# A change to a kernel

A Trainium2 kernel in Tile. Each change is traced through the code before it is run; then its result is given, and at the end why.

## The inputs

From the reference program:

~~~python
D_MODEL = 1024
BATCH = 1
SEQ = 256
DEPTH = 1
DEC_BATCH = 8
DEC_SEQ = 4
PAST_LEN = 2048
PAGE_SIZE = 128
D_CONV = D_MODEL // 2
CONV_WIDTH = 31
D_SSM = D_MODEL // 2
SSM_GROUP = 16
SSM_GROUPS = D_SSM // SSM_GROUP
SSM_STATE = 64
N_EXPERTS = 32
TOP_K = 4
D_FF = D_MODEL
SWIGLU_LIMIT = 7.0
SWIGLU_ALPHA = 1.702
DT_MIN = 1e-3
DT_MAX = 1e-1
LN_EPS = 1e-5
DN_ALPHA = (2 * DEPTH) ** 0.25
DN_BETA = (8 * DEPTH) ** -0.25
IN_COLS = 2 * D_CONV + D_SSM + 2 * D_MODEL
kernel_name = "gated_conv_s5_moe_decoder_step"
_first_inputs = setup_inputs
_narrow_inputs = setup_inputs
~~~

## The kernel

This version passes the check below. Parts that the changes do not touch are left out, as marked.

~~~python
import concourse.bass as bass
from concourse import mybir
F32 = mybir.dt.float32
I32 = mybir.dt.int32
U32 = mybir.dt.uint32
BF16 = mybir.dt.bfloat16
F32R = mybir.dt.float32r
AF = mybir.ActivationFunctionType
ALU = mybir.AluOpType
PSUM = bass.MemoryType.PSUM
P = 128
LEAD, KEEP = 2, 4
ON = {"B00": "V", "B01": "V", "B20": "V", "B21": "V", "B31": "V", "C10": "V", "C11": "V", "C20": "V", "C21": "V", "C30":
      "V", "C31": "V", "C40": "V", "C41": "V", "H2": "G", "L11": "V", "M0": "G", "M1": "G", "M2": "G", "R00": "V", "R01": "G",
      "R11": "G", "R21": "G", "R31": "G", "T00": "V", "T01": "A", "T02": "V", "T03": "A", "T10": "V", "T11": "A", "T20": "V",
      "T21": "A", "T30": "V", "T32": "V", "U01": "A", "U02": "V", "U03": "V", "U11": "A", "U12": "V", "U22": "V", "U23": "V",
      "U30": "G", "U32": "V", "W0": "V", "W2": "V", "W4": "V", "a0": "G", "a2": "G", "b01": "V", "b02": "V", "b03": "V", "b11":
      "V", "b20": "V", "b21": "V", "b22": "V", "b23": "V", "b30": "G", "b32": "G", "b33": "V", "g2": "G", "l2": "G", "l5": "G",
      "l6": "G", "m5": "V", "m7": "V", "n31": "G", "n33": "G", "n51": "G", "o0": "V", "o2": "V", "o3": "V", "o6": "V", "o7": "V",
      "p2": "G", "p6": "G", "pw4": "V", "q10": "G", "q11": "G", "q12": "G", "q15": "G", "q2": "G", "q5": "G", "q9": "G", "s1":
      "G", "sg2": "G", "sv0": "G", "x0": "V", "x1": "V", "x2": "V", "x3": "V", "y00": "A", "y10": "A", "y12": "A", "y21": "V",
      "y22": "A", "y31": "V", "z0": "V", "z1": "V", "z2": "V", "z3": "V", "z4": "V", "z6": "V"}
ORDER = """C3 w0 C2 C0 W0 C1 s0 s1 w1 W1 s2 w2 W2 s3 U0 g0 U1 U3 U2 w3 m t C4 a0 D3 W3 S0 r m D1 S1 S2 L0 D1 R0 L1 R1 m m g1 R2 a1 T m
R3 g2 D2 a2 g3 y0 a3 A1 y1 D1 F D1 A1 D8 x2 D2 m D3 x1 A1 m A2 D3 m D1 q8 e D1 A1 D1 A1 q11 A1 y2 D2 m A1 X1 D1 A1 D1 y3 D1
m q4 A1 q10 A1 D1 G0 X2 A1 q14 D1 A1 G1 A1 q9 G2 A1 q12 D1 A1 m D1 m x0 D2 A1 q15 A1 D3 A1 D2 q6 m D1 m D1 A1 D1 A1 D1 q7 D2
A1 D1 b0 q13 q2 A1 D1 A1 q0 A2 D1 G3 D1 m A1 D3 q1 D1 x3 q5 i D1 X3 A1 q3 m D1 m D1 o0 A1 D1 A1 m X0 o1 E M b1 n0 b2 o2 o3
b3 n1 n2 o4 I h0 n3 o5 n4 o6 o7 p0 p1 p2 h1 p3 p4 p5 p6 p7 p8 p9 k""".split()
MED = {"hh0": 0, "mg0": 0, "hh1": 1, "mg1": 1, "cb": 2, "mgh0": 2, "cs": 3, "mgh1": 3, "bb": 4, "H0": 4, "ge": 4, "sq": 4,
       "vh": 4, "xsq0": 4, "H1": 5, "yh": 5, "xa0": 5, "zs": 6, "rs": 6, "xa1": 6, "U": 7, "sv2": 7,
       "xsq1": 7, "b1m": 2, "v": 8, "hm0": 8, "scr": 7, "r4": 9, "yx": 9, "hm1": 9}
SBUF = 212 * 1024 - 4352
MAGIC = 12582912.0
TWO_PI = 6.283185
ALPHA = 2.0 ** 0.25
EPS = 1e-5
ENG = mybir.EngineType
# ... lines 37 to 42 stand in the diff
        self.nc, self.base, self.size, self.n = nc, nc.sbuf_top, size, 0
    def at(self, off, shape, dt, name):
        self.n += 1
        return self.nc.alloc_sbuf_tensor_at(f"{name}.{self.n}", list(shape), dt, offset=self.base + off)[:]
class Region:
    def __init__(self, mem, lo, hi):
        self.mem, self.lo, self.hi, self.tags = mem, lo, hi, {}
    def take(self, size):
        o = self.lo
        self.lo += -(-size // 32) * 32
        assert self.lo <= self.hi, (self.lo, self.hi)
        return o
    def reserve(self, tag, size, bufs=1):
        if tag not in self.tags:
            self.tags[tag] = [self.take(size) for _ in range(bufs)]
        return self.tags[tag]
    def tile(self, shape, dt, name, tag=None, bufs=1):
        size = 2 if dt == BF16 else 4
        for n in shape[1:]:
            size *= n
        o = self.reserve(tag or name, size, bufs)
        o.append(o.pop(0))
        return self.mem.at(o[-1], shape, dt, name)
class Slots:
    def __init__(self, mem, offs, words):
        self.mem, self.ready, self.words, self.held = mem, list(offs), words, {}
    def get(self, name, at=0):
        assert self.ready and name not in self.held, (name, list(self.held))
        self.held[name] = self.ready.pop(self.ready.index(at) if at else 0)
        return self.view(name, name)
    def view(self, name, new, lo=0, n=None):
# ... lines 74 to 82 stand in the diff
    def tr(name):
        return psum(name, 3, "tr")
    def small(shape, name, dt=F32, r=fp):
        return r.tile(shape, dt, name)
    o = fp.take(2240)
    early, late = (Region(fp.mem, o, o + 2240) for _ in range(2))
    def med(name, shape=(4, 288), low=None):
        n = 1
        for d in shape:
            n *= d
        t = (ms.view(name, low) if low else ms.get(name, mo[MED[name]]))[:, 0:n]
# ... lines 94 to 96 left out
    def part(name, new, i, n):
        return ms.view(name, f"{new}{i}", 288 * n * i, 288 * n).rearrange("p (a b) -> p a b", a=n)
    def h512(name):
        return fp.tile([P, 512], F32, tag="sg", bufs=2, name=name)
    def split(x, hi, lo, e=nc.vector):
        nc.scalar.copy(hi.bitcast(F32R), x)
        e.tensor_tensor(lo.bitcast(F32R), x, hi, op=ALU.subtract)
    def on(key, least="V"):
        return {"V": V, "G": g, "A": nc.scalar}[ON.get(key, least)]
    def cp(key, out, in_, least="A"):
        e = on(key, least)
        (e.copy if e is nc.scalar else e.tensor_copy)(out, in_)
    def wsplit(name, x, half, k, e):
        hi = fp.tile([P, 1024], F32, tag="hi", bufs=3, name=f"{name}h{half}")
        lo = wr.view(name, f"{name}l{half}", 1024 * half, 1024)
        split(x[:, 1024 * half:1024 * half + 1024], hi, lo, e)
        return [y.rearrange("p (k n) -> p k n", k=k) for y in (hi, lo)]
# ... lines 114 to 123 left out
    def tp(out, in_):
# ... lines 125 to 128 left out
    V = nc.vector
# ... lines 130 to 149 left out
    for nm, w in (("b_ada", 48), ("b_in", 28), ("b_dw", 4), ("conv_ln_g", 4), ("conv_ln_b", 4), ("b_pw", 8),
                  ("b_sv", 8), ("b_sg", 8), ("b_out", 8), ("ln1_g", 8), ("ln1_b", 8)):
# ... lines 152 to 191 left out
    V.tensor_scalar(kq, th, 0.15915494309189535, MAGIC, op0=ALU.mult, op1=ALU.add)
    V.tensor_scalar(kq, kq, MAGIC, None, op0=ALU.subtract)
# ... lines 194 to 196 left out
    V.tensor_scalar(ut, th, 0.15915494309189535, None, op0=ALU.mult)
    def frac(x, tmp):
        V.tensor_scalar(tmp, x, MAGIC, None, op0=ALU.add)
        V.tensor_scalar(tmp, tmp, MAGIC, None, op0=ALU.subtract)
# ... lines 201 to 232 left out
    tt(fr, fr, den.unsqueeze(1).to_broadcast([P, 2, 16]), op=ALU.mult)
# ... lines 234 to 255 left out
    G = ((slice(0, 64), slice(0, 16)), (slice(64, 128), slice(16, 32)))
# ... lines 257 to 269 left out
    tab = small([P, 2048], "tab")
# ... lines 271 to 276 left out
    nc.scalar.activation(tab, tab, AF.Sin, scale=TWO_PI)
# ... lines 278 to 282 left out
    W = [slot(f"W{i}").rearrange("p (a q) -> p a q", a=16) for i in range(2)]
# ... lines 284 to 306 left out
            on(f"C{k}{i}", "G").tensor_tensor(cld[i][:, :, k - 1], s4[:, i, o], s4[:, i, o + 1], op=ALU.subtract)
# ... lines 308 to 314 left out
        for nm in ORDER:
# ... lines 316 to 331 left out
    for nm in ORDER:
# ... lines 333 to 353 left out
        for _ in range(n):
# ... lines 355 to 394 left out
    def proj(nm, x=hx, ps=None, ks=None):
        ps = ps or psum(f"z{nm}")
        h, l, _ = ws[nm]
# ... lines 398 to 411 left out
    X = {}
    def st_s(j):
        ps = proj(f"s{j}")
# ... lines 415 to 438 left out
    def st_a(j):
        pa, sg = proj(f"a{j}"), X["sg"]
# ... lines 441 to 469 left out
        for _ in range(n):
            next(taps["D"], None)
    def st_A(n):
        for _ in range(n):
# ... lines 474 to 481 left out
        on(f"x{i}", "G").tensor_tensor(t, c, w, op=ALU.mult)
# ... lines 483 to 487 left out
    def gt(j):
# ... lines 489 to 493 left out
        ps = proj(f"q{j}")
        nc.scalar.activation(gt(j), ps, AF.Sigmoid, bias=vcol("b_in", 12 + j))
# ... lines 496 to 502 left out
    def st_S(n):
# ... lines 504 to 509 left out
        S = []
# ... lines 511 to 527 left out
    after = (slice(1, 64), slice(0, 63)), (slice(72, 73), slice(63, 64))
# ... lines 529 to 547 left out
                    on(f"R2{i}", "V" if i else "G").tensor_tensor(H[i][:, :, o], wv[:, 0, :, m], csn[:, i, :, m], op=ALU.mult)
# ... lines 549 to 583 left out
        ps, T, dg = psum("T"), X["T"], X["dg"]
# ... lines 585 to 604 left out
        ps = psum(f"y{r}")[:, 0:288].rearrange("p (j n) -> p j n", j=4)
# ... lines 606 to 636 left out
        h, l, _ = ws[f"{nm}{j - j % 2}"]
        c = slice(j % 2 * P, j % 2 * P + P)
        ps = psum(f"{nm}{j}")
# ... lines 640 to 649 left out
    lga = cst["lga"]
    def st_M(_):
        g1c, a2, b2 = md[1][:, 0:8], md[2][:, 0:8], md[1][:, 8:16]
        X.update(g1c=g1c, a2=a2, b2=b2)
# ... lines 654 to 664 left out
    def st_o(j):
# ... lines 666 to 671 left out
        pg = proj4("sg", j, X["ys"])
        sg = h512(f"sgs{j}")[:, 0:288]
        nc.scalar.activation(sg, pg, AF.Sigmoid, bias=vcol("b_sg", j))
        on(f"z{j}", "G").tensor_tensor(sg, sg, gt(8 + j), op=ALU.mult)
        pv = proj4("sv", j, X["ys"])
        V.scalar_tensor_tensor(mg(j), pv, vcol("b_sv", j), sg, op0=ALU.add, op1=ALU.mult)
        if j == 7:
            ms.free("yx", "yh")
    def st_E(_):
        st_D(100)
        st_A(100)
        fp.tags["hi"].insert(0, min(fp.tags["tap"]))
        ms.free("cb", "cs")
        X["on512"] = small([P, P], "on512", r=late2)
        g.memset(X["on512"], 1.0 / 512.0)
        g.tensor_tensor(v[0][:, :, 256:288].rearrange("p j (s i) -> p j s i", i=4), vs,
                        vcols("b_dw", 4).unsqueeze(2).unsqueeze(3).to_broadcast([P, 4, 8, 4]), op=ALU.add)
    def st_b(i):
        if i == 0:
            X["bs"] = slot("b1s")[0:32]
            nc.sync.dma_start(X["bs"], A["b1"][0])
        bs, bm = X["bs"], h512(f"bm{i}")[0:32, 0:256].bitcast(BF16)
        c = slice(512 * i, 512 * i + 512)
        for n, o in enumerate((b1h[0:32, c], bm)):
            cp(f"b{i}{n}", o, bs[:, c])
            if n:
                cp(f"b{i}2", b1h[32:64, c], bs[:, c])
            on(f"B{i}{n}", "G").tensor_tensor(bs[:, c], bs[:, c], o, op=ALU.subtract)
        cp(f"b{i}3", b1h[64:96, c], bs[:, c])
        if i == 3:
            wr.free("b1s")
    M = (P, P, 32)
    lgt = small([P, 3, 32], "lgt", r=late)
    lgb = small([P, 3, 32], "lgb", r=late)
    def st_i(_):
        wrt = X["wrt"] = small([P, 8, 32], "wrt", r=late2)
        q.dma_start(wrt, A["w_router"][0].rearrange("(k p) e -> p k e", p=P))
        X["brt"] = small([P, 32], "brt", r=late)
        q.dma_start(X["brt"], A["b_router"].to_broadcast([P, 32]))
        X["tri"] = small([P, P], "tri", r=late2)
# ... lines 712 to 717 stand in the diff
        X["bb"] = [b2[:, :, 0:1].to_broadcast([P, 8, P]), small([P, 8, 32], "b2s", r=late2)]
        g.tensor_copy(X["bb"][1].rearrange("p k (s i) -> p k s i", i=4), b2[:, :, 1:9].unsqueeze(3).to_broadcast([P, 8, 8, 4]))
        g.tensor_tensor(X["wrp"], X["wrt"], a2[:, :, 0:1].to_broadcast([P, 8, 32]), op=ALU.mult)
    def st_h(i):
        m = M[i + 1]
        for h in range(2):
            ps = psum(f"h2b{i}_{h}")
            for k in range(4):
                nc.tensor.matmul(ps[0:m, k * P:k * P + P], X["bb"][i][:, 4 * h + k], ident, start=True, stop=True)
            nc.scalar.copy(X["h2b"][0:m, i, 512 * h:512 * h + 512], ps[0:m])
        ps = psum(f"lgb{i}")
# ... lines 729 to 732 left out
    def st_n(i):
        if i == 0:
# ... lines 735 to 737 left out
            for c in (slice(0, 2), slice(2, 4)):
                tt(v[0][:, c], v[0][:, c], pmn[:, 0:288].unsqueeze(1).to_broadcast([P, 2, 288]), op=ALU.subtract)
            X["sq"] = med("sq")
            nc.scalar.activation(X["sq"], v[0], AF.Square)
        elif i == 1:
# ... lines 743 to 745 left out
            ms.free("sq")
            rs = X["rs"] = med("rs", (1, 288))[:, 0]
            nc.scalar.activation(rs, pvr[:, 0:288], AF.Sqrt, bias=cst["eps"])
        elif i == 2:
            V.reciprocal(X["rs"], X["rs"])
            X["sv2"] = med("sv2")
            for h in range(2):
                c = slice(2 * h, 2 * h + 2)
                on(f"n2{h}").tensor_tensor(v[0][:, c], v[0][:, c], X["rs"].unsqueeze(1).to_broadcast([P, 2, 288]), op=ALU.mult)
            ms.free("rs")
        elif i == 3:
# ... lines 757 to 771 left out
        ps = tr("g2")
# ... lines 773 to 776 left out
    def st_p(j):
        if j == 0:
            X["mgh"] = [med(f"mgh{i}") for i in range(2)]
            X["mgl"] = [part(f"mg{i // 4}", f"mgl{i // 4}", i % 4, 1)[:, 0] for i in range(8)]
            xa = X["xa"] = [med(f"xa{i}") for i in range(2)]
# ... lines 782 to 798 left out
    for nm in ORDER:
        do[nm[0]](int(nm[1:] or 0))
        pump()
    xa, wrt, wrp, brt, tri, h2b, g1c, a2, mgh, mgl = (X[n] for n in (
# ... lines 803 to 809 left out
    first = [psum(f"zo{j}") for j in range(3)]
# ... lines 811 to 814 left out
        ps = first[j][:, 0:288] if j < 3 else proj(f"o{j}", mp)
# ... lines 816 to 850 left out
    ps = psum("lgv")
# ... lines 852 to 855 left out
    nc.scalar.activation(rsc[:, 0:2], ps[:, 96:98], AF.Sqrt, bias=cst["eps"])
    nc.scalar.activation(rsc[0:32, 2:3], ps[0:32, 98:99], AF.Sqrt, bias=cst["eps"][0:32])
    V.reciprocal(rsc, rsc)
    for t in range(3):
        V.scalar_tensor_tensor(lgt[0:M[t], t], ps[0:M[t], 32 * t:32 * t + 32], rsc[0:M[t], t:t + 1], lgb[0:M[t], t], op0=ALU.mult, op1=ALU.add)
    for j in range(8):
        y, z = hm[j // 4][:, j % 4, 0:256], xa[j // 4][:, j % 4, 0:256]
# ... lines 863 to 866 left out
    def to_rows(t, h):
        ps, m = psum(f"th{t}_{h}"), M[t]
        for i in range(4):
            tp(ps[0:m, i * P:i * P + P], hm[h][:, i, t * P:t * P + m])
        c = slice(512 * h, 512 * h + 512)
        V.scalar_tensor_tensor(h2[0:m, t, c], ps[0:m], rsc[0:m, t:t + 1], h2b[0:m, t // 2, c], op0=ALU.mult, op1=ALU.add)
    tv8 = small([P, 3, 8], "tv8", r=late)
    ti8 = small([P, 3, 8], "ti8", U32, late)
# ... lines 875 to 879 left out
    oh = h512("oh")[:, 0:384].rearrange("p (t e k) -> p t e k", t=3, k=4)
    msk = small([P, 3, 32], "msk", r=late)
    tt(oh, iotaj[:, 0:32].unsqueeze(1).unsqueeze(3).to_broadcast([P, 3, 32, 4]),
       tf8[:, :, 0:4].unsqueeze(2).to_broadcast([P, 3, 32, 4]), op=ALU.is_equal)
    V.tensor_reduce(msk, oh, axis=mybir.AxisListType.X, op=ALU.add)
    for rr in (slice(32, 64), slice(64, 128)):
        V.memset(msk[rr, 2], 0.0)
    ps = tr("pos")[:, 0:96].rearrange("p (t e) -> p t e", t=3)
    to_rows(0, 0)
    to_rows(1, 0)
    to_rows(0, 1)
    nc.tensor.matmul(ps, tri, msk, start=True, stop=False)
    nc.tensor.matmul(ps[:, 1:3], ones[:, 0:1].to_broadcast([P, P]), msk[:, 0:1].to_broadcast([P, 2, 32]), start=False, stop=False)
    nc.tensor.matmul(ps[:, 2], ones[:, 0:1].to_broadcast([P, P]), msk[:, 1], start=False, stop=True)
    V.tensor_copy(cnt[32:33], ps[32:33, 2])
    V.scalar_tensor_tensor(posm, ps, 1.0, msk, op0=ALU.add, op1=ALU.mult)
# ... lines 896 to 901 stand in the diff
    nc.scalar.activation(rsc[32:64, 2:3], ones[32:64, 0:1], AF.Sigmoid)
    sm = small([P, 3, 1], "sm", r=late)
    V.tensor_reduce(sm, ex, axis=mybir.AxisListType.X, op=ALU.add)
    V.reciprocal(sm, sm)
    tt(ex, ex, sm.to_broadcast([P, 3, 4]), op=ALU.mult)
    tt(oh, oh, ex.unsqueeze(2).to_broadcast([P, 3, 32, 4]), op=ALU.mult)
    V.tensor_reduce(comb, oh, axis=mybir.AxisListType.X, op=ALU.add)
# ... lines 909 to 926 stand in the diff
    b1v = b1s3.rearrange("p (u c n) -> p u c n", u=2, c=4)
    todo = [(e, i) for e in range(NE) for i in range(12)]
    at = (NE - 1) * 12 + TAIL
    todo[at:at] = [(NE, i) for i in range(len(tail))]
    def load(n):
        for e, i in todo[:n]:
            t = wring.get(f"w_{e}_{i}").rearrange("p (h d) -> p h d", h=2)
            if e == NE:
                tail[i](t)
            elif i < 8:
                nc.sync.dma_start(t.rearrange("p h d -> p (h d)"), w1[e, i * P:(i + 1) * P, :])
            else:
                nc.sync.dma_start(t, w2[e, (i - 8) * 2 * P:(i - 7) * 2 * P, :].rearrange("(h p) d -> p h d", p=P))
            wt.setdefault(e, []).append(t)
        del todo[:n]
# ... lines 942 to 969 stand in the diff
        sg = at_(o_sg + 1024 * m, [P, 256], f"sg{nm}")
        nc.scalar.activation(sg, g1, AF.Sigmoid, scale=1.702)
# ... lines 972 to 978 stand in the diff
            if k in fill:
# ... lines 980 to 991 stand in the diff
        for m, (a, t) in enumerate(bs):
            for h in range(2):
                o = 256 * m + 128 * h
                nc.tensor.transpose(tp[:, o:o + P], a[:, h * P:h * P + P], ident)
        for m, (a, t) in enumerate(bs):
            nc.scalar.copy(t, tp[:, 256 * m:256 * m + 256])
    def ff2(e, b, ys, r, fill={}):
        y = bank("CBA"[b and 1 + b % 2], f"y_{e}_{b}")
        at = ats[b if b < 2 else 2 + b % 2]
        for kt in range(8):
            if kt in fill:
                fill[kt]()
            c, h = kt // 2, kt % 2
            for q in range(4):
                nc.tensor.matmul(y[32 * q:32 * q + 32, 0:256], at[:, h * P + 32 * c:h * P + 32 * c + 32],
                                 wt[e][8 + c][:, h, 256 * q:256 * q + 256], start=kt == 0, stop=kt == 7, tile_position=(0, 32 * q))
        for q in range(4):
            i, s = slice(32 * q, 32 * q + 32), slice(256 * q, 256 * q + 256)
# ... lines 1010 to 1048 stand in the diff
            u = at_(o_atx, [P, 256], f"us{nm}")
# ... lines 1050 to 1081 stand in the diff
        with tc.If(reg > 32 * b, label=f"{half}{e}_{b}"):
            if b < 5:
                hint(e, reg, half, b + 1)
            end = f(b)
            if b < 5:
                rest(e, reg, half, f, b + 1)
# ... lines 1088 to 1118 stand in the diff
            return end
        rest(e, reg, "b", f)
        return None if e + 1 == NE else tokens(e + 1)
    steps = pre()
    load(len(wring.ready))
    def step(n=1):
        for _ in range(n):
# ... lines 1126 to 1153 stand in the diff
                    nc.gpsimd.tensor_tensor(acc[:, t], acc[:, t], g[:, 0], op=ALU.mult)
                    nc.gpsimd.tensor_tensor(acc[:, t], acc[:, t], x[:, t], op=ALU.add)
                nc.gpsimd.tensor_tensor(accs, accs, g[:, 1, 256:512], op=ALU.mult)
                nc.gpsimd.tensor_tensor(accs, accs, g[:, 1, 0:256], op=ALU.add)
            if last:
                nc.gpsimd.tensor_tensor(wt[NE][0][0:64, 0], ysp[0:64], wt[NE][1][0:64, 0], op=ALU.mult)
# ... lines 1160 to 1169 stand in the diff
                final("", p1, gst, wt[NE][0][:, 0], ysp, wt[NE][1])
            if e == 0:
                step(3)
                nc.gpsimd.memset(ysp[64:128], 0.0)
def kernel_body(tc, A, O, ring):
    nc = tc.nc
    mem = Mem(nc, SBUF)
    cp = Region(mem, 0, 33 * 1024 + 512)
    with tc.tile_pool(name="dram", bufs=1, space=bass.MemoryType.DRAM) as dr:
        cc = cp.tile([P, 480], F32, name="consts")
        nc.scalar.dma_start(cc, A["params"][:, 0:480])
        ones = cp.tile([P, 4], F32, name="ones")
        nc.vector.memset(ones, 1.0)
        eps = cp.tile([P, 1], F32, name="eps")
        nc.vector.memset(eps, EPS)
        cst = {"ident": cc[:, 0:128], "iota": cc[:, 128:448], "pm32": cc[:, 448:480], "ones": ones, "eps": eps, "lga": cp.tile([P, 16], F32, name="lga")}
        o = cp.take(12288)
# ... lines 1187 to 1199 stand in the diff
        wr = Slots(mem, [cp.take(0) + 8192 * i for i in range(ring)], 2048)
        o = cp.lo + 8192 * ring
        fp, sb = Region(mem, o, SBUF), Region(mem, o, SBUF)
        mo = [fp.take(4672) for _ in range(4)]
        fp.reserve("hi", 4096, 3)
        fp.reserve("tap", 2048, 2)
        m6 = [fp.take(4672) for _ in range(6)]
        mo += [m6[i] for i in (0, 4, 5, 1, 2, 3)]
        fp.reserve("tab", 8192)
# ... lines 1209 to 1215 stand in the diff
                for n, size in sizes.items():
                    place[n] = sb.take(size)
                assert sb.lo <= end, (sb.lo, end)
                sb.lo = end
            wr.ready += [sb.take(8192) for _ in range((m6[4] - sb.lo) // 8192)]
            put(m6[4], acts=2048, accs=1024, G=1536)
# ... lines 1222 to 1228 stand in the diff
            nc.gpsimd.dma_start(b2s, A["b2"][0])
            ident = cst["ident"]
            def pre():
                ps = pm.tile([P, 512], F32, tag="m", bufs=2, name="cbt")
                for t in range(3):
                    nc.tensor.transpose(ps[0:32, t * P:t * P + P], comb[:, t, :], ident)
                cbt = mem.at(place["sg"], [96, 288], F32, "cbts")[64:96]
                nc.scalar.copy(cbt, ps[0:32, 0:288])
                for t in range(2):
                    for n in range(2):
                        ps = pm.tile([P, 512], F32, tag="sc", bufs=2, name=f"b2_{t}_{n}")
                        nc.tensor.matmul(ps, cbt[:, t * P:t * P + P], b2s[:, n * 512:n * 512 + 512], start=True, stop=True)
                        a = acc[:, t, n * 512:n * 512 + 512]
                        nc.vector.tensor_tensor(a, a, ps, op=ALU.add)
                ps = pm.tile([P, 512], F32, tag="sc", bufs=2, name="b2_s")
                for c in range(4):
                    nc.tensor.matmul(ps[32 * c:32 * c + 32, 0:256], cbt[:, 256:288], b2s[:, c * 256:c * 256 + 256],
                                     start=True, stop=True, tile_position=(64, 32 * c))
                nc.vector.tensor_tensor(accs, accs, ps[:, 0:256], op=ALU.add)
                yield
                ps = pm.tile([P, 512], F32, tag="sc", bufs=2, name="rsb")
                dg = mem.at(place["G"], [P, 3, P], F32, "dg")
                for t in range(3):
                    m = P if t < 2 else 32
                    nc.vector.tensor_scalar(dg[0:m, t, 0:m], ident[0:m, 0:m], rsc[0:m, t:t + 1], None, op0=ALU.mult)
                    nc.tensor.matmul(ps[:, t * P:t * P + m], ones[0:m, 0:1].to_broadcast([m, P]), dg[0:m, t, 0:m], start=True, stop=True)
                for j in range(8):
                    x = xa[j // 4][:, j % 4]
# ... lines 1257 to 1263 stand in the diff
                        for i in range(4):
                            nc.tensor.transpose(ps[:, i * P:i * P + P], xa[h][:, i, t * P:t * P + P], ident)
                        nc.scalar.copy(ys[:, 512 * h:512 * h + 512], ps)
                    nc.scalar.dma_start(x1d[t * P:t * P + P], ys)
                    if t:
                        break
                    ps = pm.tile([P, 512], F32, tag="m", bufs=2, name="txs")
                    xs = mem.at(place["G"], [P, 256], F32, "x1ss")
                    for j in range(8):
                        c, i = j // 2, j % 2
                        nc.tensor.matmul(ps[32 * c:32 * c + 32, i * P:i * P + P], xa[j // 4][:, j % 4, 256:288], ident,
                                         start=True, stop=True, tile_position=(0, 32 * c))
                    nc.scalar.copy(xs, ps[:, 0:256])
                    nc.scalar.dma_start(xsd, xs)
                    yield
                wr.free("xa")
            def tail_x(t):
                nc.sync.dma_start(t, x1d.rearrange("(t p) d -> p t d", t=2))
            def tail_g(t):
                nc.sync.dma_start(t[:, 0], modd[0:1, 0:1024].to_broadcast([P, 1024]))
                nc.sync.dma_start(t[:, 1, 0:256], xsd)
                for c in range(4):
                    n = slice(256 * c, 256 * c + 256)
                    nc.sync.dma_start(t[32 * c:32 * c + 32, 1, 256:512], modd[1:9, n].unsqueeze(1).to_broadcast([8, 4, 256]))
                    for i, w in enumerate(("ln2_g", "ln2_b")):
                        nc.sync.dma_start(t[32 * c:32 * c + 32, 1, 512 + 256 * i:768 + 256 * i], A[w][:, n].to_broadcast([32, 256]))
            lnt = mem.at(h2off, [P, 2, 1024], F32, "lnt")
            yp = O["y_prompt"].rearrange("b (t p) d -> p (b t) d", p=P)
            H = [slice(0, 512), slice(512, 1024)]
            def ln_rows():
                for i, n in enumerate(("ln2_g", "ln2_b")):
                    nc.sync.dma_start(lnt[:, i], A[n].to_broadcast([P, 1024]))
            def psum(name, tag):
                return pm.tile([P, 512], F32, tag=tag, bufs=1 + (len(tag) > 1), name=name)
            def first(nm):
                p1 = [psum(f"s1{h}{nm}", "AB"[h]) for h in range(2)]
                for h in range(2):
                    nc.tensor.matmul(p1[h], ident, acc[:, 1, H[h]], start=True, stop=False)
                return p1
            def final(nm, p1, gst, ysg, ys, g):
# ... lines 1304 to 1326 left out
                ss = psum(f"ss{nm}", "D")
                for c in range(4):
                    nc.tensor.matmul(ss[32 * c:32 * c + 32, 0:256], gst[:, 256:288], ys[:, c * 256:c * 256 + 256],
                                     start=True, stop=True, tile_position=(0, 32 * c))
                for h in range(2):
                    share(1, h, p1[h], False)
                V.tensor_scalar(m4, cst["pm32"].unsqueeze(1).to_broadcast([P, 4, 32]), 0.25, None, op0=ALU.mult)
                m4 = m4.rearrange("p c n -> p (c n)")
                for h in range(2):
                    V.tensor_tensor(acc[:, 0, H[h]], acc[:, 0, H[h]], p0[h], op=ALU.add)
                    V.bn_stats(sts[0][:, h], acc[:, 0, H[h]])
                V.bn_aggr(mvs[0][:, 0:2], sts[0])
                r0 = rstd(mvs[0], mvs[0][:, 1:2])
                V.tensor_tensor(u, ss[:, 0:256], g[:, 1, 256:512], op=ALU.mult)
                r0()
                for h in range(2):
                    norm_p(acc[:, 0, H[h]], acc[:, 0, H[h]], mvs[0], lnt[:, 0, H[h]], lnt[:, 1, H[h]], h == 0)
                V.tensor_tensor(accs, accs, u, op=ALU.add)
                V.bn_stats(sq[:, 0:6], accs)
                V.bn_aggr(sq[:, 8:10], sq[:, 0:6])
                mm = psum(f"fm{nm}", "sc")
# ... lines 1348 to 1355 left out
                V.scalar_tensor_tensor(sq[:, 11:12], sq[:, 10:11], sq[:, 10:11], sq[:, 9:10], op0=ALU.mult, op1=ALU.add)
                mm = psum(f"fv{nm}", "sc")
                nc.tensor.matmul(mm[:, 0:1], m4, sq[:, 11:12], start=True, stop=True)
                r1()
                r2 = rstd(mv, mm[:, 0:1])
                norm(acc[:, 1, H[0]], p1[0], mvs[1], lnt[:, 0, H[0]], lnt[:, 1, H[0]])
                r2()
                norm(acc[:, 1, H[1]], p1[1], mvs[1], lnt[:, 0, H[1]], lnt[:, 1, H[1]])
                norm(accs, accs, mv, g[:, 1, 512:768], g[:, 1, 768:1024])
# ... lines 1365 to 1371 stand in the diff
_OUT = [('y_prompt', (1, 256, 1024)), ('y_sample', (128, 256)), ('states', (128, 2, 16, 9)),
        ('conv_s', (128, 4, 8, 30)), ('conv_p', (128, 4, 30))]
_RING = 12
def _layout(I):
    import numpy as np
    f = np.float32
    def cols(v):
        return v.reshape(-1, 128).T
    def gp(v):
        return v.reshape(16, 128).T
    c = np.concatenate([I['c_prompt'], I['c_sample']])
# ... lines 1383 to 1385 left out
    parts = [np.eye(128), np.broadcast_to(np.arange(320), (128, 320)), np.tile(np.eye(32), (4, 1)),
             np.triu(np.ones((128, 128)), 1),
             c.T.reshape(8, 128, 9).transpose(1, 0, 2).reshape(128, 72),
             gp(I['lam_re'][0]), gp(I['lam_im'][0]), gp(np.repeat(I['log_dt'][0], 64)), np.tile(I['d_skip'][0].reshape(16, 32).T, (4, 1))]
# ... lines 1390 to 1392 left out
    x = np.concatenate([I['x_prompt'][0], I['x_sample'].reshape(32, 1024)])
    w = I['w_in'][0]
    sel = [np.arange(1024, 1280), np.arange(1280, 1536)]
    sel += [np.concatenate([np.arange(j * 128, j * 128 + 128), np.arange(512 + j * 128, 640 + j * 128)]) for j in range(4)]
    sel += [np.arange(1536 + 256 * j, 1792 + 256 * j) for j in range(8)]
    L = {n: I[n] for n in _RAW}
    L['params'] = np.concatenate([p.astype(f) for p in parts], 1)
    L['xT'] = x.T.reshape(8, 128, 288).transpose(1, 0, 2)
    L['scT'] = I['state_conv'][0].reshape(240, 4, 128).transpose(2, 1, 0)
    L['w_in'] = np.stack([w[:, s].reshape(8, 128, 2, 128).transpose(1, 2, 0, 3).reshape(128, 2048) for s in sel])
# ... lines 1403 to 1405 left out
    return {n: np.ascontiguousarray(a, dtype=f) for n, a in L.items()}
def _unlayout(R):
    import numpy as np
    st = R['states'].reshape(2, 64, 2, 16, 9).transpose(2, 4, 3, 0, 1).reshape(2, 9, 32, 64)
    cs = R['conv_s'].transpose(2, 3, 1, 0).reshape(1, 8, 30, 512)
    cp = R['conv_p'].transpose(2, 1, 0).reshape(1, 1, 30, 512)
    c = np.ascontiguousarray
    return (R['y_prompt'], c(R['y_sample'].reshape(4, 8, 4, 256).transpose(1, 2, 0, 3)).reshape(8, 4, 1024), c(cp), c(st[0:1, 0:1]), c(st[1:2, 0:1]), c(cs), c(st[0:1, 1:]), c(st[1:2, 1:]))
def kernel(**inputs):
# ... lines 1415 to 1419 left out
    arrays, A, O = {}, {}, {}
    for name, a in _layout({n: np.asarray(v) for n, v in inputs.items()}).items():
        arrays[f"in_{name}_dram"] = a
        A[name] = nc.dram_tensor(f"in_{name}_dram", a.shape, mybir.dt.from_np(a.dtype), kind="ExternalInput").ap()
    for name, shape in _OUT:
        O[name] = nc.dram_tensor(f"out_{name}_dram", shape, F32, kind="ExternalOutput").ap()
# ... lines 1426 to 1429 left out
~~~

## The check

Each version is built for the chip and then run in the instruction-level simulator with its race detector on. The run must end, and the outputs must be finite and agree with the reference within bounds. A version can fail by a data race, a semaphore race, a deadlock, NaN or inf, wrong values, a read of memory that it has not written, or a refusal by the build. The simulator fills memory that was never written with NaN and refuses most reads of bytes that still belong to an earlier tile. Tile gives a tile its slot at its first write; tiles of one tag take their slots in the order in which the code first writes them, while other ready work may be reordered; a deadlock over slots is found when the kernel is built.

## Change 1, to the kernel above

~~~diff
--- before.py
+++ after.py
@@ -37,6 +37,7 @@
 NE = 32
 NB = 9
 TAIL = 0
+NONE = 512
 class Mem:
     def __init__(self, nc, size):
         nc.alloc_sbuf_tensor("sbuf", (P, size // 4), F32, side="right")
@@ -74,9 +75,10 @@
         return self.mem.at(self.held[name] + 4 * lo, (P, n or self.words), F32, new)
     def free(self, *names):
         self.ready += [self.held.pop(n) for n in names]
-def front(tc, A, O, cst, wr, mo, ms, fp, pm, hp, hl, h2, comb, posm, cnt, modd, rsc, b1h):
+def front(tc, A, O, cst, wr, mo, ms, fp, pm, hp, hl, h2, h2d, cm, posm, cnt, modd, rsc, b1h):
     nc = tc.nc
     ident, iotaj, ones = cst["ident"], cst["iota"], cst["ones"]
+    comb = cm[:, :, :, 0]
     slot = wr.get
     def psum(name, bufs=4, tag="mm"):
         return pm.tile([P, 512], F32, tag=tag, bufs=bufs, name=name)
@@ -712,6 +714,11 @@
         q.dma_start(X["tri"], A["params"][:, 480:608])
     def st_I(_):
         g.memset(lgt, 0.0)
+        pid = h512("pid")[:, 0:P]
+        g.tensor_tensor(pid, ident, iotaj[:, 0:P], op=ALU.mult)
+        V.tensor_reduce(pid[:, 0:1], pid, axis=mybir.AxisListType.X, op=ALU.add)
+        for t in range(3):
+            g.tensor_scalar(cm[:, t, :, 1], pid[:, 0:1].to_broadcast([P, 32]), 1.0, float(P * t - NONE), op0=ALU.mult, op1=ALU.add)
         X["wrp"] = small([P, 8, 32], "wrp", r=late2)
         a2, b2 = X["a2"], X["b2"]
         X["h2b"] = fp.tile([P, 2, 1024], F32, "h2b", "tab")
@@ -896,6 +903,8 @@
     V.tensor_scalar(posm, posm, -1.0, None, op0=ALU.add)
     for t, h in ((1, 1), (2, 0), (2, 1)):
         to_rows(t, h)
+    for t in range(3):
+        g.dma_start(h2d[t * P:t * P + M[t]], h2[0:M[t], t])
     ex = small([P, 3, 4], "ex", r=late)
     tt(ex, tv8[:, :, 0:4], tv8[:, :, 0:1].to_broadcast([P, 3, 4]), op=ALU.subtract)
     nc.scalar.activation(ex, ex, AF.Exp)
@@ -909,18 +918,21 @@
     for rr in (slice(32, 64), slice(64, 128)):
         V.memset(comb[rr, 2], 0.0)
     return xa, lga
-def moe(tc, sb, wring, pm, ident, iotaj, h2, comb, posm, cnt, b1s3, sel, place, acc, accs, w1, w2, tail, pre, ln_rows, first, final):
+def moe(tc, sb, wring, pm, ident, iotaj, h2, h2d, h2off, cm, posm, cnt, b1s3, sel, place, acc, accs, w1, w2, tail, pre, ln_rows, first, final):
     nc = tc.nc
     engs = [ENG.PE, ENG.DVE, ENG.Activation]
+    with_pool = engs + [ENG.Pool]
     def at_(o, shape, name):
         return sb.mem.at(o, shape, F32, name)
     def bank(tag, name):
         return pm.tile([P, 512], F32, tag=tag, bufs=1, name=name)
-    o_ac, o_s, o_g1, o_sg, o_ht, o_yp, o_y1, o_g, o_gst, o_ac2, o_htx, o_atx = (
-        place[n] for n in ("acts", "S", "g1", "sg", "ht", "ysp", "y1", "G", "gst", "acts2", "htx", "atx"))
+    o_ac, o_g1, o_sg, o_ht, o_yp, o_y1, o_g, o_gst, o_ac2, o_atx, o_tab = (
+        place[n] for n in ("acts", "g1", "sg", "ht", "ysp", "y1", "G", "gst", "acts2", "atx", "tab"))
     acts = [at_(o + 1024 * j, [P, 256], f"acts{2 * i + j}") for i, o in enumerate((o_ac, o_ac2, o_ac2 + 2048)) for j in range(2)]
     ats = [at_(o + 1024 * j, [P, 256], f"at{2 * i + j}") for i, o in enumerate((o_sg, o_atx)) for j in range(2)]
-    hts = [at_(o, [P, 4, P], f"ht{i}") for i, o in enumerate((o_ht, o_htx))]
+    gs, gsx = (at_(h2off + 4096 * i, [P, 1024], f"gs{i}") for i in range(2))
+    ht, htx = at_(o_ht, [P, 8, P], "ht"), at_(h2off + 8192, [P, 8, P], "htx")
+    tabs = [(t[:, 0:2], t[:, 2:3].bitcast(U32)) for t in (at_(o_tab + 32 * i, [P, 3], f"tab{i}") for i in range(5))]
     ysp = at_(o_yp, [P, 1024], "ysp")
     ysx = at_(o_y1, [P, 1024], "ysx")
     wt = {}
@@ -942,28 +954,42 @@
     def done(e, ks):
         wring.free(*(f"w_{e}_{k}" for k in ks))
         load(len(ks))
-    def onehot(e, p):
-        s = at_(o_sg if p else o_s, [P, 3, 64], f"S_{e}_{p}")
-        nc.vector.tensor_tensor(s, iotaj[:, p * 64:p * 64 + 64].unsqueeze(1).to_broadcast([P, 3, 64]),
-                                posm[:, :, e:e + 1].to_broadcast([P, 3, 64]), op=ALU.is_equal)
+    def onehot(e, lo=None):
+        s = at_(o_g, [P, 3, P], f"S_{e}_{lo}")
+        if lo is None:
+            o, bc = s.rearrange("p t (n s) -> p t n s", n=2), [P, 3, 2, 64]
+            i, x = iotaj[:, 0:64].unsqueeze(1).unsqueeze(2), posm[:, :, e:e + 2].unsqueeze(3)
+        else:
+            o, bc = s, [P, 3, P]
+            i, x = iotaj[:, lo:lo + P].unsqueeze(1), posm[:, :, e:e + 1]
+        nc.vector.tensor_tensor(o, i.to_broadcast(bc), x.to_broadcast(bc), op=ALU.is_equal)
         return s
-    def gather_mm(e, p, s):
-        nm = f"_{e}_{p}"
-        g = pm.tile([P, 512], F32, tag="m", bufs=2, name=f"ga{nm}")
+    def lists(e, s, tab, pair):
+        nm, n = f"_{e}_{pair}", 4 if pair else 2
+        (tf, ti), ps = tab, pm.tile([P, 512], F32, tag="m", bufs=2, name=f"li_{e}_{pair}")
         for t in range(3):
-            for c in range(2):
-                nc.tensor.matmul(g[64 * c:64 * c + 64, :], s[:, t, :], h2[:, t, c * 512:c * 512 + 512],
-                                 start=t == 0, stop=t == 2, tile_position=(0, 64 * c))
-        gs = at_(o_g1, [P, 512], f"gs{nm}")
-        nc.scalar.copy(gs, g)
-        return gs
-    def gather_tr(e, p, gs):
-        ht = hts[p > 0]
-        tp = pm.tile([P, 4, P], F32, tag="m", bufs=2, name=f"gt_{e}_{p}")
-        for h in range(4):
-            nc.tensor.transpose(tp[:, h], gs[:, h * P:h * P + P], ident)
-        nc.scalar.copy(ht, tp)
-        return ht
+            nc.tensor.matmul(ps[:, 0:n], s[:, t], cm[:, t].rearrange("p e c -> p (e c)")[:, 2 * e:2 * e + n], start=t == 0, stop=t == 2)
+        nc.vector.tensor_scalar(tf[:, 0:1], ps[:, 1:2], float(NONE), None, op0=ALU.add)
+        nc.vector.tensor_copy(ti, tf[:, 0:1])
+        for i in range(2) if pair else ():
+            nc.vector.tensor_copy(tf[64 * i:64 * i + 64, 1:2], ps[64 * i:64 * i + 64, 2 * i:2 * i + 1])
+        if not pair:
+            nc.vector.tensor_copy(tf[:, 1:2], ps[:, 0:1])
+    def fetch(g, tab):
+        nc.gpsimd.indirect_dma_start(out=g, out_offset=None, in_=h2d, in_offset=bass.IndirectOffsetOnAxis(ap=tab[1], axis=0),
+                                     bounds_check=287, oob_is_err=False)
+    def columns(nm):
+        for h in range(2):
+            tp = pm.tile([P, 4, P], F32, tag="m", bufs=2, name=f"gt{nm}_{h}")
+            for i in range(4):
+                nc.tensor.transpose(tp[:, i], gs[:, P * (4 * h + i):P * (4 * h + i) + P], ident)
+            (nc.vector.tensor_copy if h else nc.scalar.copy)(ht[:, 4 * h:4 * h + 4], tp)
+    def columns_x(nm, m):
+        r = slice(64 * m, 64 * m + 64)
+        tp = pm.tile([P, 8, 64], F32, tag="m", bufs=2, name=f"gt{nm}")
+        for k in range(8):
+            nc.tensor.transpose(tp[:, k], gsx[r, P * k:P * k + P], ident[r, r])
+        nc.scalar.copy(htx[:, :, r], tp)
     def silu(nm, a, g, m=0):
         g1 = at_(o_g1 + 1024 * m, [P, 256], f"g1{nm}")
         nc.vector.tensor_scalar_min(g1, g[:, 0:256], 7.0)
@@ -972,7 +998,7 @@
         nc.vector.tensor_scalar(a, g[:, 256:512], -7.0, 7.0, op0=ALU.max, op1=ALU.min)
         nc.vector.scalar_tensor_tensor(a, a, 1.0, g1, op0=ALU.add, op1=ALU.mult)
         nc.vector.tensor_tensor(a, a, sg, op=ALU.mult)
-    def ff1_mm(e, ht, r, w, outs, fill={}):
+    def ff1_mm(e, h, w, outs, fill={}):
         for c, (o, tp) in enumerate(outs):
             nc.tensor.matmul(o, sel[0:96, e:e + 1].to_broadcast([96, w]), b1v[0:96, :, c, :], start=True, stop=False, tile_position=tp)
         for k in range(8):
@@ -980,12 +1006,12 @@
                 fill[k]()
             wk = wt[e][k].rearrange("p u (c n) -> p c u n", c=4)
             for c, (o, tp) in enumerate(outs):
-                nc.tensor.matmul(o, ht[:, k % 4, 64 * (k // 4) + r:64 * (k // 4) + r + w], wk[:, c], start=False, stop=k == 7,
-                                 tile_position=tp)
+                nc.tensor.matmul(o, h[:, k], wk[:, c], start=False, stop=k == 7, tile_position=tp)
     def ff1(e, b, fill={}):
         gu = bank("ABC"[b and 1 + b % 2], f"gu_{e}_{b}")
         outs = [(gu[32 * c:32 * c + 32, :].rearrange("p (u n) -> p u n", u=2), (0, 32 * c)) for c in range(4)]
-        ff1_mm(e, hts[b > 1], 32 * (b % 2), 32, outs, fill)
+        h = htx[:, :, 32 * b - 64:32 * b - 32] if b > 1 else ht[:, :, 64 * (e % 2) + 32 * b:64 * (e % 2) + 32 * b + 32]
+        ff1_mm(e, h, 32, outs, fill)
         silu(f"_{e}_{b}", acts[b], gu, b % 2)
     def act_tr(nm, bs, tag="D"):
         tp = bank(tag, f"at{nm}")
@@ -1010,39 +1036,24 @@
             if e + 1 == NE and b < 2:
                 nc.vector.tensor_tensor(wt[NE][0][r:r + 32, 0, s], y[i, 0:256], wt[NE][1][i, 0, s], op=ALU.mult)
             (nc.vector.tensor_copy if q % 2 and b else nc.scalar.copy)(ys[r:r + 32, s], y[i, 0:256])
-    def gates_a(o, e, p, n):
-        nm = f"_{e}_{p}_{n}"
-        ne, np = (n, 1) if p == 0 else (1, n)
-        g = at_(o, [P, 3, n, 64], f"G{nm}")
-        bc = [P, 3, n, 64]
-        io = iotaj[:, p * 64:p * 64 + 64 * np].rearrange("p (n s) -> p n s", n=np).unsqueeze(1).to_broadcast(bc)
-        def per(x):
-            return x[:, :, e:e + ne].unsqueeze(3).to_broadcast(bc)
-        nc.vector.tensor_tensor(g, io, per(posm), op=ALU.is_equal)
-        nc.vector.tensor_tensor(g, g, per(comb), op=ALU.mult)
+    def gates(o, nm, tab):
+        g = at_(o, [P, 288], f"gst{nm}")
+        nc.vector.tensor_scalar(g, iotaj[:, 0:288], tab[0][:, 0:1], tab[0][:, 1:2], op0=ALU.is_equal, op1=ALU.mult)
         return g
-    def gates_b(o, nm, g, n):
-        W = 64 * n
-        gp = pm.tile([P, 512], F32, tag="m", bufs=2, name=f"gp{nm}")
-        for t in range(3):
-            nc.tensor.transpose(gp[0:W, t * P:t * P + P], g[:, t].rearrange("p e s -> p (e s)"), ident)
-        gst = at_(o, [P, 288], f"gst{nm}")
-        nc.scalar.copy(gst[0:W], gp[0:W, 0:288])
-        return gst
-    def scatter(nm, gst, ys, W, gated=False):
+    def scatter(nm, gst, ys, gated=False):
         for t in range(2):
             for n in range(2):
                 sc = pm.tile([P, 512], F32, tag="sc", bufs=2, name=f"sc{nm}_{t}_{n}")
-                nc.tensor.matmul(sc, gst[0:W, t * P:t * P + P], ys[0:W, n * 512:n * 512 + 512], start=True, stop=True)
+                nc.tensor.matmul(sc, gst[:, t * P:t * P + P], ys[:, n * 512:n * 512 + 512], start=True, stop=True)
                 a = acc[:, t, n * 512:n * 512 + 512]
                 if gated:
-                    u = at_(o_htx, [P, 512], f"u{nm}_{t}_{n}")
+                    u = at_(o_g1, [P, 512], f"u{nm}_{t}_{n}")
                     nc.vector.tensor_tensor(u, sc, wt[NE][1][:, 0, n * 512:n * 512 + 512], op=ALU.mult)
                     sc = u
                 nc.vector.tensor_tensor(a, a, sc, op=ALU.add)
         ss = pm.tile([P, 512], F32, tag="sc", bufs=2, name=f"ss{nm}")
         for c in range(4):
-            nc.tensor.matmul(ss[32 * c:32 * c + 32, 0:256], gst[0:W, 256:288], ys[0:W, c * 256:c * 256 + 256],
+            nc.tensor.matmul(ss[32 * c:32 * c + 32, 0:256], gst[:, 256:288], ys[:, c * 256:c * 256 + 256],
                              start=True, stop=True, tile_position=(0, 32 * c))
         ss = ss[:, 0:256]
         if gated:
@@ -1050,32 +1061,34 @@
             nc.vector.tensor_tensor(u, ss, wt[NE][1][:, 1, 256:512], op=ALU.mult)
             ss = u
         nc.vector.tensor_tensor(accs, accs, ss, op=ALU.add)
-    def more(e, reg, p):
-        nm = f"_{e}_{p}"
-        ht = gather_tr(e, p, gather_mm(e, p, onehot(e, p)))
-        gu = [bank("BC"[m], f"gu{nm}_{m}") for m in range(2)]
-        ff1_mm(e, ht, 0, 64, [(gu[c // 2][64 * (c % 2):64 * (c % 2) + 64, :].rearrange("p (u n) -> p u n", u=2), (0, 64 * (c % 2)))
-                              for c in range(4)])
-        for m in range(2):
-            silu(f"{nm}_{m}", ats[2 + m], gu[m], m)
-        act_tr(nm, list(zip(ats[2:], ats[:2])))
-        gst = gates_b(o_atx, nm, gates_a(o_g1, e, p, 1), 1)
-        y = bank("B", f"y{nm}")
-        for kt in range(8):
-            c, h = kt // 2, kt % 2
+    def more(e, reg):
+        nm, tab = f"_{e}_m", tabs[4]
+        lists(e, onehot(e, 192), tab, 0)
+        fetch(gsx, tab)
+        def part(m):
+            columns_x(f"{nm}{m}", m)
+            gu = [bank("BC"[i], f"gu{nm}{m}_{i}") for i in range(2)]
+            ff1_mm(e, htx[:, :, 64 * m:64 * m + 64], 64,
+                   [(gu[c // 2][64 * (c % 2):64 * (c % 2) + 64, :].rearrange("p (u n) -> p u n", u=2), (0, 64 * (c % 2))) for c in range(4)])
+            for i in range(2):
+                silu(f"{nm}{m}_{i}", ats[2 + i], gu[i], i)
+            act_tr(f"{nm}{m}", list(zip(ats[2:], ats[:2])))
+            y = bank("B", f"y{nm}{m}")
+            for kt in range(8):
+                c, h = kt // 2, kt % 2
+                for q in range(2):
+                    nc.tensor.matmul(y[64 * q:64 * q + 64, :], ats[c // 2][:, h * P + 64 * (c % 2):h * P + 64 * (c % 2) + 64],
+                                     wt[e][8 + c][:, h, 512 * q:512 * q + 512], start=kt == 0, stop=kt == 7, tile_position=(0, 64 * q))
             for q in range(2):
-                nc.tensor.matmul(y[64 * q:64 * q + 64, :], ats[c // 2][:, h * P + 64 * (c % 2):h * P + 64 * (c % 2) + 64],
-                                 wt[e][8 + c][:, h, 512 * q:512 * q + 512], start=kt == 0, stop=kt == 7, tile_position=(0, 64 * q))
-        for q in range(2):
-            nc.scalar.copy(ysx[0:64, 512 * q:512 * q + 512], y[64 * q:64 * q + 64, :])
-        scatter(nm, gst, ysx, 64, e + 1 == NE)
-        if 64 * p + 64 < 32 * NB:
-            with tc.If(reg > 64 * p + 64):
-                more(e, reg, p + 1)
+                nc.scalar.copy(ysx[64 * m:64 * m + 64, 512 * q:512 * q + 512], y[64 * q:64 * q + 64, :])
+        part(0)
+        with tc.If(reg > 256):
+            part(1)
+        scatter(nm, gates(o_atx, nm, tab), ysx, e + 1 == NE)
     def hint(e, reg, half, b):
         tc.mark_branch_hint_location(f"{half}{e}_{b}", hint=reg > 32 * b, engines=engs)
     def tokens(e):
-        reg = nc.values_load(cnt[32:33, e:e + 1], engines=engs, min_val=0, max_val=288)
+        reg = nc.values_load(cnt[32:33, e:e + 1], engines=with_pool, min_val=0, max_val=288)
         hint(e, reg, "a", 1)
         return reg
     def rest(e, reg, half, f, b=1):
@@ -1088,31 +1101,24 @@
             if end:
                 end()
     def ph1(e, reg):
-        ss = {}
         def f(b):
-            if b in (1, 3):
-                ss[b // 2 + 1] = onehot(e, b // 2 + 1)
-            else:
-                if b < 5:
-                    gather_tr(e, b // 2, gather_mm(e, b // 2, ss.pop(b // 2)))
+            if b in (2, 4):
+                columns_x(f"_{e}_{b}", b // 2 - 1)
             ff1(e, b)
             if b == 5:
                 with tc.If(reg > 192):
-                    more(e, reg, 3)
+                    more(e, reg)
         rest(e, reg, "a", f)
         hint(e, reg, "b", 1)
         ff1(e, 0, {5: lambda: act_tr(f"_{e}_1", [(acts[1], ats[1])])})
     def ph2(e, reg):
-        gs = []
         def f(b):
             end, fill = None, {}
-            if b == 1:
-                gs.append(gates_a(o_g, e, 1, 2))
             if b == 2:
-                nm, gst = f"_{e}_x", []
-                fill[2] = lambda: gst.append(gates_b(o_g, nm, gs.pop(), 2))
+                nm = f"_{e}_x"
+                gst = gates(o_g, nm, tabs[2 + e % 2])
                 def end():
-                    scatter(nm, gst[0], ysx, P, e + 1 >= NE)
+                    scatter(nm, gst, ysx, e + 1 >= NE)
             if b < 5:
                 fill[4] = lambda: act_tr(f"_{e}_{b + 1}", [(acts[b + 1], ats[2 + (b + 1) % 2])])
             ff2(e, b, *((ysp, 64 * (e % 2) + 32) if b == 1 else (ysx, 32 * b - 64)), fill)
@@ -1126,28 +1132,38 @@
             if "xa" in wring.held and next(steps, 0) == 0:
                 load(1)
     with tc.manual_schedule(engines={ENG.PE, ENG.DVE, ENG.Activation, ENG.Pool}):
-        gather_tr(0, 0, gather_mm(0, 0, onehot(0, 0)))
-        for t in (acc, accs, ysp[0:64], ysx, *acts[1:]):
+        s = onehot(0)
+        for h in range(2):
+            g = pm.tile([P, 512], F32, tag="m", bufs=2, name=f"ga{h}")
+            for t in range(3):
+                nc.tensor.matmul(g, s[:, t], h2[:, t, 512 * h:512 * h + 512], start=t == 0, stop=t == 2)
+            (nc.vector.tensor_copy if h else nc.scalar.copy)(gs[:, 512 * h:512 * h + 512], g)
+        columns("_0")
+        lists(0, s, tabs[0], 1)
+        lists(0, onehot(0, 64), tabs[2], 0)
+        for t in (gsx, acc, accs, ysp[0:64], ysx, *acts[1:]):
             nc.gpsimd.memset(t, 0.0)
+        fetch(gsx, tabs[2])
         reg = tokens(0)
         for e in range(NE):
-            last = e + 1 == NE
+            last, j = e + 1 == NE, e // 2
             if not last:
-                s = onehot(e + 1, 0)
+                s = onehot(e + 1, 64)
             ph1(e, reg)
             done(e, range(8))
             if e % 2 == 0 and e:
-                scatter(f"_{e}", gst, ysp, P)
+                scatter(f"_{e}", gst, ysp)
+            if not last:
+                lists(e + 1, s, tabs[2 + (e + 1) % 2], 0)
+                fetch(gsx, tabs[2 + (e + 1) % 2])
             reg = ph2(e, reg)
-            gates = e == 1 or e and e % 2 == 0
-            if gates:
-                ga = gates_a(o_g, e - e % 2, 0, 2)
             if e:
                 step()
-            if not last:
-                gs = gather_mm(e + 1, 0, s)
-            if gates:
-                gst = gates_b(o_gst, f"_{e}", ga, 2)
+            if e == 1 or e and e % 2 == 0:
+                gst = gates(o_gst, f"_{e}", tabs[j % 2])
+            if e % 2 == 0 and e + 2 < NE:
+                lists(e + 2, onehot(e + 2), tabs[(j + 1) % 2], 1)
+                fetch(gs, tabs[(j + 1) % 2])
             if e == NE - 2:
                 x, g = wt[NE]
                 for t in range(2):
@@ -1160,10 +1176,10 @@
                 ln_rows()
             act_tr(f"_{e}", [(acts[0], ats[0])])
             if last:
-                nc.scalar.activation(at_(o_s, [P, 1], "sqrt"), ident[:, 0:1], AF.Sqrt)
+                nc.scalar.activation(at_(o_g, [P, 1], "sqrt"), ident[:, 0:1], AF.Sqrt)
                 p1 = first("")
-            else:
-                gather_tr(e + 1, 0, gs)
+            elif e % 2:
+                columns(f"_{e + 1}")
             ff2(e, 0, ysp, 64 * (e % 2))
             done(e, range(8, 12))
             if last:
@@ -1187,13 +1203,15 @@
         hp, hl = ([mem.at(o + 2304 * i, [P, 2, 288], F32, f"{n}{i}") for i in range(4)] for n in ("hp", "hl"))
         h2off = o
         h2 = mem.at(h2off, [P, 3, 1024], F32, "h2")
-        comb = cp.tile([P, 3, 32], F32, name="comb")
+        cm = cp.tile([P, 3, 32, 2], F32, name="cm")
+        comb = cm[:, :, :, 0]
         posm = cp.tile([P, 3, 32], F32, name="posm")
         cnt = cp.tile([P, 32], I32, name="cnt")
         sel = cp.tile([P, 32], BF16, name="sel")
         nc.vector.tensor_copy(sel, cc[:, 448:480])
         rsc = cp.tile([P, 3], F32, name="rsc")
         b1h = cp.tile([P, 2048], BF16, name="b1h")
+        h2d = dr.tile([288, 1024], F32, name="h2d")
         modd = dr.tile([9, 1024], F32, name="modd")
         x1d = dr.tile([256, 1024], F32, name="x1d")
         xsd = dr.tile([P, 256], F32, name="xsd")
@@ -1209,7 +1227,7 @@
         ms = Slots(mem, mo, 1168)
         with tc.tile_pool(name="fps", bufs=1, space=PSUM) as pm:
             with tc.manual_schedule(engines={ENG.PE, ENG.DVE, ENG.Activation, ENG.Pool}):
-                xa, lga = front(tc, A, O, cst, wr, mo, ms, fp, pm, hp, hl, h2, comb, posm, cnt, modd, rsc, b1h)
+                xa, lga = front(tc, A, O, cst, wr, mo, ms, fp, pm, hp, hl, h2, h2d, cm, posm, cnt, modd, rsc, b1h)
         with tc.tile_pool(name="mps", bufs=1, space=PSUM) as pm:
             place = {}
             def put(end, **sizes):
@@ -1222,7 +1240,7 @@
             wr.ready.append(sb.take(8192))
             wr.get("xa", m6[4])
             put(m6[5] + 4672, gst=1152)
-            put(SBUF, acts2=4096, htx=2048, atx=2048, acc=8192, ysp=4096, S=768, y1=4096, g1=2048, ht=2048, sg=2048, dm=64)
+            put(SBUF, acts2=4096, atx=2048, acc=8192, ysp=4096, y1=4096, g1=2048, ht=4096, sg=2048, tab=160)
             acc = mem.at(place["acc"], [P, 2, 1024], F32, "acc")
             accs = mem.at(place["accs"], [P, 256], F32, "accs")
             b2s = mem.at(place["ysp"], [96, 1024], F32, "b2")[64:96]
@@ -1257,7 +1275,7 @@
                     nc.vector.tensor_tensor(x, x, ps[:, 0:288], op=ALU.mult)
                     nc.gpsimd.tensor_scalar(x, x, lga[:, j:j + 1], lga[:, 8 + j:9 + j], op0=ALU.mult, op1=ALU.add)
                 yield
-                ys = mem.at(place["htx"], [P, 1024], F32, "x1s")
+                ys = mem.at(place["acts2"], [P, 1024], F32, "x1s")
                 for t in range(2):
                     for h in range(2):
                         ps = pm.tile([P, 512], F32, tag="m", bufs=2, name=f"tx{t}_{h}")
@@ -1365,7 +1383,7 @@
                 for t, h in ((0, 0), (1, 0), (1, 1), (0, 1)):
                     nc.scalar.dma_start(yp[:, t, H[h]], acc[:, t, H[h]])
                 nc.scalar.dma_start(O["y_sample"], accs)
-            moe(tc, sb, wr, pm, ident, cst["iota"], h2, comb, posm, cnt, b1h, sel, place, acc, accs,
+            moe(tc, sb, wr, pm, ident, cst["iota"], h2, h2d, h2off, cm, posm, cnt, b1h, sel, place, acc, accs,
                 A["w1"][0], A["w2"][0], [tail_x, tail_g], pre, ln_rows, first, final)
 _RAW = ['x_prompt', 'x_sample', 'w_ada', 'w_router', 'b_router',
         'w1', 'b1', 'w2', 'b2', 'ln2_g', 'ln2_b']
~~~

### Trace

1. The diff in order.
 - `NONE = 512` is added. `front` takes `h2d` and `cm`, and `comb` becomes `cm[:, :, :, 0]`.
 - `st_I` computes token ids into `cm[..., 1]` through `h512("pid")`.
 - Pool stores `h2` to DRAM `h2d`.
 - `moe` gets `gs`, `gsx`, `htx` over the bytes of `h2`, an 8-block `ht`, and five `tabs`.
 - `onehot` always writes `o_g`. `lists`, `fetch`, `columns` and `columns_x` replace the matmul gather; tag "m" is reused.
 - `ff1_mm` and `ff1` index `h[:, k]`. `gates` replaces `gates_a` and `gates_b`; scatter's `u` moves to `o_g1`.
 - `more` handles 192..319 in two parts. `tokens` also loads on Pool.
 - The main loop is reordered. `S`, `htx`, `dm` leave `place`, `tab` joins, and `x1s` moves to `acts2`.

2. Token ids. `ident * iota` summed along X gives p on partition p. The reduce writes `pid[:, 0:1]` over its own input, but the single result comes at the end of the row. Then `cm[:, t, :, 1] = p + 128t - 512`, on Pool, SBUF only. For t=2, p=31: 287-512. All 32 columns are equal. `pid` rotates in tag "sg"; its value is consumed at once, in the same function.

3. `comb` as a strided view: `V.tensor_reduce(comb, oh...)` and the two memsets of `comb[rr, 2]` write column 0 of every pair. Column 1 comes from step 2. No byte of `cm` stays unwritten before `lists`.

4. `lists` for a pair at e=0: `s[:, t]` has 128 columns, slot 64n+s for expert n. The moving operand is columns 0..3, that is comb0, id, comb1, id. `ps[:, 1:2]` serves both halves because the id column does not depend on the expert. Adding 512 gives the id, or 512 for an empty slot. Gates come from column 0 for slots 0..63 and column 2 for 64..127. At e=30 the slice is 60..64 of 64. Unrouted tokens have `posm` = -1 and match no slot. The float-to-U32 copy takes values in 0..512. This closes.

5. `fetch`: `bounds_check=287, oob_is_err=False` skips 512, so skipped rows keep old bytes. Are those finite? `gs` is filled entirely by the two `ga{h}` copies; `gsx` gets `memset 0.0` first. Both are written before the first fetch. An empty slot holds id 512, which no iota column 0..287 equals, so `gates` gives zero there.

6. Overlay of `h2`: `gs` is bytes 0..4095, `gsx` 4096..8191, `htx` 8192..12287 of a 12288-byte area. At h=0 the matmuls read columns 0:512 of every t, and the copy overwrites t=0 columns 0:512. At h=1 columns 512:1024 are read, still intact. `gsx` is cleared only after both. The DMAs to `h2d` read the same bytes; Tile tracks write-after-read and the DRAM read-after-write by waits. The Trainium skill's DMA page says a DMA reading what an earlier one wrote must wait for its semaphore, since the queue alone does not order them; `h2d` is a Tile DRAM tile, so that wait is generated.

7. `h2d` is 288 rows: writes of 128, 128 and 32 cover 0..287. Every id fetched is inside.

8. `ht` and order: `columns` transposes block k of `gs` into `ht[:, k]`, the d-block `wt[e][k]` expects. At e=0 and e=1, `ht` columns 0..63 and 64..127 are read. Pair (2,3) is fetched into `gs` at e=0 after `columns("_0")`, and `columns("_2")` runs at e=1 after `ph1(1)`. At e=29 the pair (30,31), fetched at e=28, is transposed. Right.

9. `gsx`: slots 64..191 of expert e, in `tabs[2 + e % 2]`. b=2 transposes rows 0..63 and b=4 rows 64..127; `htx[:, :, 32b-64:32b-32]` gives 0..31 up to 96..127. The next expert's fetch stands after `ph1`, the last reader. `ident[r, r]` shares partitions with its input, and the output is [128, 8, 64], 2 KiB, one bank.

10. Gate tables: e=1 reads `tabs[0]` (pair 0), e=2 reads `tabs[1]` (filled at e=0) and then fills `tabs[0]`. At e=30, j=15 reads `tabs[1]`, filled at e=28 with j+1=15. Scatter at e=2 uses the `gst` of e=1 before it is replaced. Closes.

11. Does anything overwrite `o_g` while it is live? `s = onehot(e + 1, 64)` is written before `ph1(e, reg)` and read by `lists(e + 1, s, ...)` after it. Inside `ph1`, `more` runs `onehot(e, 192)` at the same `o_g` when `reg > 192`. In that branch the next list is built from positions 192..319 of expert e: a real loss, with finite wrong values. It needs one expert to take more than 192 of 288 tokens. Mean load is 288·4/32 = 36. The printed inputs give no such skew, though the prompt tokens share one shift. On the other path nothing else in `ph1` touches `o_g`. `ph2`'s `gates(o_g...)` and the `dg`, `xs` tiles come after `lists`.

12. `x1s` in `acts2`: steps run after `ph2` or at the end of e=0, when the values in `acts[2:]` are no longer needed (a later `act_tr` in `ph2` can still transpose one before `ph1` rewrites it, into a result that nothing uses). The next `ph1` writes wait for the DMA. `lnt` covers `gs` and `gsx`, under `last`, after the last reader.

13. Space. Old SBUF tail: 31552 bytes; new: 4096+2048+8192+4096+4096+2048+4096+2048+160 = 30880. `cm` shifts the base by 384. 288 bytes net are gained, so the tail fits. The front's tail total cannot be formed, since its small tiles are left out. Left-out lines of `final` could name a removed place; that is not guessed at.

14. Pool in branches: `values_load` now includes Pool, needed because `fetch` sits under `tc.If`. Hints stay on three engines; PSUM is never touched by Pool.

15. Weighing: the one fault found is the overwritten one-hot of step 11, conditional on a load above 192, five times the mean. The riskiest ordinary access is `gs` over `h2` with DMAs and matmuls still reading, closed by the h-order and tracked waits of step 6. The forecast is that the version passes, with wrong values as the alternative if an input is so skewed.

Verdict before the run: it passes the check (chance of passing: 68 in 100).

### Result

The version passed the check. It also gave the right result on a Trainium2 chip.

## Why change 1 passed

A near version read memory that it had not written, or went out of bounds:

~~~text
RuntimeError: Attempt to read data for sbuf tensor S_8_64.654_9682 (id: 660) accessed memory that's potentially conflicting with
  - gst_7_x.685_10309 (line 47, 
~~~

From that version to this one:

~~~diff
--- before.py
+++ after.py
@@ -933,5 +933,5 @@
     gs, gsx = (at_(h2off + 4096 * i, [P, 1024], f"gs{i}") for i in range(2))
     ht, htx = at_(o_ht, [P, 8, P], "ht"), at_(h2off + 8192, [P, 8, P], "htx")
-    tabs = [(t[:, 0:2], t[:, 2:3].bitcast(U32)) for t in (at_(o_tab + 32 * i, [P, 3], f"tab{i}") for i in range(4))]
+    tabs = [(t[:, 0:2], t[:, 2:3].bitcast(U32)) for t in (at_(o_tab + 32 * i, [P, 3], f"tab{i}") for i in range(5))]
     ysp = at_(o_yp, [P, 1024], "ysp")
     ysx = at_(o_y1, [P, 1024], "ysx")
@@ -1063,5 +1063,5 @@
         nc.vector.tensor_tensor(accs, accs, ss, op=ALU.add)
     def more(e, reg):
-        nm, tab = f"_{e}_m", tabs[3]
+        nm, tab = f"_{e}_m", tabs[4]
         lists(e, onehot(e, 192), tab, 0)
         fetch(gsx, tab)
@@ -1117,5 +1117,5 @@
             if b == 2:
                 nm = f"_{e}_x"
-                gst = gates(o_g, nm, tabs[2])
+                gst = gates(o_g, nm, tabs[2 + e % 2])
                 def end():
                     scatter(nm, gst, ysx, e + 1 >= NE)
@@ -1154,12 +1154,12 @@
             if e % 2 == 0 and e:
                 scatter(f"_{e}", gst, ysp)
+            if not last:
+                lists(e + 1, s, tabs[2 + (e + 1) % 2], 0)
+                fetch(gsx, tabs[2 + (e + 1) % 2])
             reg = ph2(e, reg)
-            if not last:
-                lists(e + 1, s, tabs[2], 0)
-                fetch(gsx, tabs[2])
+            if e:
+                step()
             if e == 1 or e and e % 2 == 0:
                 gst = gates(o_gst, f"_{e}", tabs[j % 2])
-            if e:
-                step()
             if e % 2 == 0 and e + 2 < NE:
                 lists(e + 2, onehot(e + 2), tabs[(j + 1) % 2], 1)
@@ -1241,5 +1241,5 @@
             wr.get("xa", m6[4])
             put(m6[5] + 4672, gst=1152)
-            put(SBUF, acts2=4096, atx=2048, acc=8192, ysp=4096, y1=4096, g1=2048, ht=4096, sg=2048, tab=128)
+            put(SBUF, acts2=4096, atx=2048, acc=8192, ysp=4096, y1=4096, g1=2048, ht=4096, sg=2048, tab=160)
             acc = mem.at(place["acc"], [P, 2, 1024], F32, "acc")
             accs = mem.at(place["accs"], [P, 256], F32, "accs")
~~~

The tight spot is `o_g`, one scratch area shared by the one-hots, `ph2`'s `gates(o_g, nm, ...)` and `dg`. `s = onehot(e + 1, 64)` fills it before `ph1(e, reg)`, and `lists(e + 1, s, ...)` must read it before another tile lands there. Here `lists` stands after `ph1` and before `reg = ph2(e, reg)`; the `done` and `scatter` calls between `ph1` and `lists` do not write `o_g`.

In the near version `lists(e + 1, s, tabs[2])` came after `ph2`. For e = 7, `ph2` wrote `gst_7_x` at `o_g` when branch b = 2 ran, that is when `reg > 64`. The later read of `S_8_64` was then refused; the message names exactly that pair. That no earlier expert tripped it likely means experts 0 to 6 stayed at 64 tokens or fewer.

The move needs a second table. `ph2(e)` still reads expert e's ids and gates after expert e+1's list is written, so the tables alternate as `tabs[2 + e % 2]` and `tabs[2 + (e + 1) % 2]`. `more` therefore goes to `tabs[4]`, with `tab=160` for five 32-byte entries. `gsx` may be refetched at that point because its last readers, `columns_x` in `ph1`, are past.

The deciding rule, that most reads of bytes now holding another tile under the old name are refused, comes from the check's description and the message; the order comes from the code.

The trace in hindsight. Step 11 decided it: it found the sharing of `o_g` and placed `ph2`'s `gates(o_g...)` after `lists`. Step 9 noted the parity table without testing that `ph2(e)` reads its table after `lists(e + 1, ...)` writes the other one.

Step 11's "with finite wrong values" is false for the check: reading `S_{e+1}_64` after `S_e_192` took its bytes would be refused, as the near message shows for `gst_7_x`. Step 15 repeats the error when it names wrong values as the alternative outcome.

The passing version still has that fault when `reg > 192`, since `onehot(e, 192)` in `more` lies between the write and `lists`. That branch was likely never taken with these inputs for an expert before the last; it was not run as a failure.

The sums in step 13 (31552, 30880, 288) recount correctly. The result settles the doubt about `gs` over `h2`.

To carry over. When a change lets a tile live across a phase call in a shared scratch offset, list every write to that offset between its write and last read, conditional branches included. If the read is moved earlier, check that its output table does not overwrite one that the phase still reads.
